# A change to a kernel

A Trainium2 kernel in raw Bass. Each change is traced through the code before it is run; then its result is given, and at the end why.

## The inputs

From the reference program:

~~~python
D_MODEL = 1024
BATCH = 1
SEQ = 256
DEPTH = 2
CHUNK = 64
Q_BLOCK = 128
EPS = 1e-6
NEG_INF = -1e30
GM_WIDTH = 512
GM_GROUPS = 4
GM_CH = GM_WIDTH // GM_GROUPS
GM_SPAN = 128
MLA_HEADS = 4
MLA_Q_RANK = 256
MLA_KV_RANK = 128
MLA_NOPE = 128
MLA_ROPE = 64
MLA_V = 128
ROPE_THETA = 10000.0
DIFF_HEADS = 4
DIFF_HEAD = 64
DIFF_V = 2 * DIFF_HEAD
REL_BUCKETS = 32
REL_MAX_DIST = 128
N_BRANCH = 3
BRANCH_WIDTH = 512
FFN_DENSE = 2816
N_EXPERTS = 8
TOP_K = 2
FFN_EXPERT = 3584
N_DENSE = (DEPTH + 1) // 2
N_MOE = DEPTH // 2
A_COLS = 2 * GM_WIDTH
C_Q_COLS = DIFF_HEADS * 2 * DIFF_HEAD
C_K_COLS = DIFF_HEADS * 2 * DIFF_HEAD
C_V_COLS = DIFF_HEADS * DIFF_V
IN_SIZES = (A_COLS, MLA_Q_RANK, MLA_KV_RANK, MLA_ROPE, C_Q_COLS, C_K_COLS, C_V_COLS)
IN_SPLITS = tuple(int(v) for v in np.cumsum(IN_SIZES)[:-1])
IN_WIDTH = int(sum(IN_SIZES))
kernel_name = 'hybrid_gmlp_mla_diffattn_moe_encoder'
~~~

The reference program's inputs, by name, type and shape:

~~~text
x: float32 [1, 256, 1024]
g_mix: float32 [2, 1024]
w_in: float32 [2, 1024, 3008]
gm_ln_g: float32 [2, 512]
gm_ln_b: float32 [2, 512]
gm_w_s: float32 [2, 4, 128, 128]
gm_b_s: float32 [2, 4, 128]
mla_g_cq: float32 [2, 256]
mla_g_ckv: float32 [2, 128]
mla_w_uq: float32 [2, 256, 768]
mla_w_ukv: float32 [2, 128, 1024]
diff_lq1: float32 [2, 64]
diff_lk1: float32 [2, 64]
diff_lq2: float32 [2, 64]
diff_lk2: float32 [2, 64]
diff_g_sub: float32 [2, 128]
rel_bias: float32 [32, 4]
w_gate: float32 [2, 3, 1024, 1024]
b_gate: float32 [2, 3, 1024]
w_branch: float32 [2, 3, 512, 1024]
w_o: float32 [2, 1024, 1024]
g_ffn: float32 [2, 1024]
ffn_w1: float32 [1, 1024, 2816]
ffn_w3: float32 [1, 1024, 2816]
ffn_w2: float32 [1, 2816, 1024]
moe_router: float32 [1, 1024, 8]
moe_w1: float32 [1, 8, 1024, 3584]
moe_w3: float32 [1, 8, 1024, 3584]
moe_w2: float32 [1, 8, 3584, 1024]
g_final: float32 [1024]
~~~

## The kernel

This version passes the check below. Parts that the changes do not touch are left out, as marked.

~~~python
import math
from contextlib import ExitStack
import concourse.bass as bass
from concourse import mybir
F32 = mybir.dt.float32
F32R = mybir.dt.float32r
I32 = mybir.dt.int32
ALU = mybir.AluOpType
ACT = mybir.ActivationFunctionType
AX = mybir.AxisListType
P = 128
TOKENS, D, DEPTH = 256, 1024, 2
# ... lines 13 to 17 left out
HEADS = 4
GM = 512
QR, KVR, NOPE, ROPE, VD = 256, 128, 128, 64, 128
HD = 64
QC = NOPE + ROPE
CW = QR + KVR + ROPE
FD, FE, NE = 2816, 3584, 8
# ... lines 25 to 33 left out
assert MORE == 1
PLAN = "WLWWL"
LIGHT, CAP = PLAN.count("L") + 1, 64
RANKED = NE - 1
LOOP = len(PLAN)
assert PLAN[0] == "W"
# ... lines 40 to 60 left out
ORDER = [(p, m, q) for p, m in ((0, 0), (0, 1), (1, 0), (1, 1), (0, 2), (2, 0), (2, 1), (1, 2), (3, 0), (3, 1), (2, 2), (3, 2))
         for q in range(pair_units(p))]
UNITS = len(ORDER)
assert UNITS == 42 and pair_width(PAIRS - 1) == 512
def unit_end(p, m):
    return max(n for n, (p2, m2, _) in enumerate(ORDER) if (p2, m2) == (p, m))
# ... lines 67 to 72 left out
RING, EHI, EHI_WORK = 14, 4, 3
EARLY = 2
HI_OF = [n % 4 if n < 36 else (n - 36) % 3 for n in range(UNITS)]
def hi_before(n):
    return max(m - UNITS * (m >= n) for m in range(UNITS) if HI_OF[m] == HI_OF[n]) + 1
# ... lines 78 to 139 left out
def encoder(nc, ins, out):
    ctx = ExitStack()
    with ctx:
# ... lines 143 to 145 left out
        def at(name, offset, shape, dtype=F32):
# ... lines 147 to 149 left out
            assert offset + size <= arena_bytes, name
# ... lines 151 to 186 left out
        def w(name, offset, shape, dtype=F32):
            return at(name, work + offset, shape, dtype)
# ... lines 189 to 204 left out
        zeros = w("zeros", o, [P, D])
        bhi[2], blo[2] = w("chi", o, [P, 4, TOKENS], F32R), w("clo", o + 4096, [P, 4, TOKENS], F32R)
        o += 12288
        sm = w("sm", o, [P, HEADS, SCORE])
        lqk = w("lqk", o + 512, [P, 4, DEPTH * HD])
        rb = w("rb", o + 2560, [BUCKETS, HEADS])
        o += 6144
        pt = [w(f"pt{i}", o + 1536 * i, [P, SCORE]) for i in range(4)]
        vsq = w("vsq", o, [P, NB, 512])
        onehot = w("onehot", o + 2048, [BUCKETS, 2 * TOKENS - 1])
        o += 6144
        qdT = w("qdT", o, [P, HEADS, TOKENS])
        kdT = w("kdT", o + 4096, [P, HEADS, TOKENS])
        merged = w("merged", o, [P, NB, D])
        o += 8192
        wukv = w("wukv", o, [P, HEADS * (NOPE + VD)])
        term = w("term", o, [P, NB, 512])
        o += 4096
        csb = w("csb", o, [P, NB, CW])
        o += 3584
        dv = w("dv", o, [P, NB, 512])
        o += 4096
        cqnT = w("cqnT", o, [P, 2, TOKENS])
        ckvnT = w("ckvnT", o + 2048, [P, TOKENS])
        krr = w("krr", o + 3072, [P, NB, P])
        od = w("od", o, [P, HEADS, NB, P])
        o += 4096
        krT = w("krT", o, [P, TOKENS])
        qt1 = w("qt1", o + 1024, [P, NB, HEADS, ROPE // 2])
        qt2 = w("qt2", o + 2048, [P, NB, HEADS, ROPE // 2])
        qro = w("qro", o + 3072, [P, NB, HEADS, ROPE])
        csq = w("csq", o + 3072, [P, NB, QR + KVR])
        qrT = w("qrT", o + 5120, [P, 2, TOKENS])
        vM = w("vM", o + 7168, [P, NB, 512])
        o += 11264
        wsr = w("wsr", o, [P, 4, P])
        gbias = [w(f"gbias{i}", o + a, [P, 512]) for i, a in enumerate((0, 4096, 6144))]
        wsT = w("wsT", o + 2048, [P, 4, P])
        lng = w("lng", o + 4096, [P, GM])
        lnb = w("lnb", o + 6144, [P, GM])
        rsb = xn[:, 0, 0:TOKENS]
        usb = xn[:, 0, :].rearrange("p (b n) -> p b n", b=NB)
        vsb = xn[:, 1, :].rearrange("p (b n) -> p b n", b=NB)
        o = 57344
        fsil = w("fsil", o, [P, 4, TOKENS])
        fh = w("fh", o + 4096, [P, 4, TOKENS])
        fhi = [w(f"fhi{i}", o + 8192 + 8192 * i, [P, 4, TOKENS], F32R) for i in range(2)]
        flo = [w(f"flo{i}", o + 12288 + 8192 * i, [P, 4, TOKENS], F32R) for i in range(2)]
        ehi = [w(f"ehi{i}", 8192 * i, [P, 2048], F32R) for i in range(EHI_WORK)]
        ehi.append(at("ehi3", over_h, [P, 2048], F32R))
        E_GATES, E_MERGED = 7, 3
        o = 8192 * (RAW + HI)
# ... lines 257 to 263 stand in the diff
        helo = w("helo", o + 4096, [P, KD, SLOT], F32R)
        Gm = w("Gm", o + 8192, [P, NB, SLOT])
        Gg = w("Gg", o + 9216, [P, NB, SLOT])
        GT = w("GT", o + 10240, [SLOT, NB, P])
        o += 11264
        ysb = at("ysb", over_h + 8192, [SLOT, D])
        hid = at("hid", over_h + 12288, [SLOT, PAIR])
        eahi = at("eahi", over_mask, [P, 8, SLOT], F32R)
        xs = xn[:, 0, :]
        ea32 = at("ea32", over_mask, [P, 8, CAP])
        last32 = at("last32", over_xn + 4096, [P, 4, CAP])
        last_hi = at("last_hi", over_xn + 4096, [P, 4, SLOT], F32R)
        last_lo = at("last_lo", over_xn + 6144, [P, 4, SLOT], F32R)
        place[0] = work + o
        lgT = keep("lgT", [NE, TOKENS])
        lg = keep("lg", [P, NB, NE])
        pair = keep("pair", [P, NB, NE * NE])
        pair2 = keep("pair2", [P, NB, NE * NE])
        rank = keep("rank", [P, NB, NE])
        sel = keep("sel", [P, NB, NE])
        ex = keep("ex", [P, NB, NE])
        lmax = keep("lmax", [P, NB])
        lsum = keep("lsum", [P, NB])
        lrec = keep("lrec", [P, NB])
        pos = keep("pos", [P, NB, NE])
        qS = keep("qS", [P, NB, SLOTS + 1])
        gS = keep("gS", [P, NB, SLOTS + 1])
        need = keep("need", [P, NM])
        idx = keep("idx", [P, NM])
        mm = keep("mm", [P, NM, NM])
        pick = keep("pick", [P, EXTRA, NM])
        qm = keep("qm", [P, NB, NE])
        tmp = keep("tmp", [P, EXTRA, NM])
        tmp2 = keep("tmp2", [P, 2, NB, EXTRA, NM])
        meta = keep("meta", [P, SLOTS + 1])
        metai = keep("metai", [P, SLOTS + 1], I32)
        place_of = keep("place_of", [P, RANKED])
        ranks = keep("ranks", [P, RANKED, RANKED])
        by_rank = keep("by_rank", [P, RANKED])
        rank_row = keep("rank_row", [P, RANKED])
        final = keep("final", [P, EXTRA + 1])
        room = keep("room", [P, NE])
        ones = keep("ones", [P, P])
        gfin = keep("gfin", [P, D])
        place[0] = -(-place[0] // 512) * 512
        ealo = keep("ealo", [P, 8, SLOT], F32R)
        he32 = keep("he32", [P, KD, CAP])
        mark = keep("mark", [P, 1])
        counts = keep("counts", [P, NE])
        shift = keep("shift", [P, NE])
        row0 = keep("row0", [P, NE])
# ... lines 315 to 321 left out
        big = [ctx.enter_context(nc.psum_tensor(f"big{i}", [P, 2, 512], F32)) for i in range(2)]
        small = ctx.enter_context(nc.psum_tensor("small", [P, 4, 512], F32))
        def sem(name):
            return ctx.enter_context(nc.semaphore(name))
# ... lines 326 to 361 left out
        qd_ready = sem("qd_ready")
        kd_ready = sem("kd_ready")
        c_ready = sem("c_ready")
        cvar_ready = sem("cvar_ready")
        csd_ready = sem("csd_ready")
        cn_ready = sem("cn_ready")
        dv_ready = sem("dv_ready")
        gelu_v = sem("gelu_v")
        vcen = sem("vcen")
        vss = sem("vss")
        vvar = sem("vvar")
        vsd = sem("vsd")
        v_ready = sem("v_ready")
        gelu_u = sem("gelu_u")
        dmax_ready = sem("dmax_ready")
        dexp_ready = sem("dexp_ready")
        dprob_ready = sem("dprob_ready")
        mmax_ready = sem("mmax_ready")
        mexp_ready = sem("mexp_ready")
        mprob_ready = sem("mprob_ready")
        odss = sem("odss")
        odvar = sem("odvar")
        odsd = sem("odsd")
        odn_ready = sem("odn_ready")
        bh_ready = [sem(f"bh_ready{i}") for i in range(3)]
        gbias_in = [sem(f"gbias_in{i}") for i in range(3)]
        gate_sum = sem("gate_sum")
        gate_done = [sem(f"gate_done{i}") for i in range(2)]
        br_read = [sem(f"br_read{i}") for i in range(2)]
        merged_ready = sem("merged_ready")
        mhi_ready = sem("mhi_ready")
        rsb_made = sem("rsb_made")
        fz_ready = sem("fz_ready")
        fsil_ready = sem("fsil_ready")
        fh_ready = sem("fh_ready")
        fhi_ready = sem("fhi_ready")
        flo_ready = sem("flo_ready")
        router_in = sem("router_in")
        fin_in = sem("fin_in")
        xt_act = sem("xt_act")
        xt_dve = sem("xt_dve")
        lgt_ready = sem("lgt_ready")
        logits_turned = sem("logits_turned")
        logits_done = sem("logits_done")
        counts_read = sem("counts_read")
        lmax_ready = sem("lmax_ready")
        lexp_ready = sem("lexp_ready")
        sel_ready = sem("sel_ready")
        pos_done = sem("pos_done")
        counted = sem("counted")
        first_gather = sem("first_gather")
# ... lines 413 to 419 stand in the diff
        g_ready = sem("g_ready")
        zero_ready = sem("zero_ready")
        zeroed = sem("zeroed")
        rows_ready = sem("rows_ready")
        scattered = sem("scattered")
        xs_in = sem("xs_in")
        y_out = sem("y_out")
        y_left = sem("y_left")
        light_turned = sem("light_turned")
        light_taken = sem("light_taken")
        marked = sem("marked")
        early_in = sem("early_in")
        early_scaled = sem("early_scaled")
        early_added = sem("early_added")
        gg_ready = sem("gg_ready")
        gather_done = sem("gather_done")
        he_ready = sem("he_ready")
        sil_done = sem("sil_done")
        act_done = sem("act_done")
        ahi_ready = sem("ahi_ready")
        alo_ready = sem("alo_ready")
        hid_turned = sem("hid_turned")
        hehi_ready = sem("hehi_ready")
        gt_done = sem("gt_done")
        gt_ready = sem("gt_ready")
        y_ready = sem("y_ready")
        y_half = sem("y_half")
        spread_done = sem("spread_done")
        spread_added = sem("spread_added")
        out_done = sem("out_done")
        skew = nc.dram_tensor("skew", [P, HEADS * (2 * TOKENS - 1)], F32, kind="Internal")
        skew_row = HEADS * (2 * TOKENS - 1)
        bias_line = nc.dram_tensor("bias_line", [HEADS, 2 * TOKENS - 1], F32, kind="Internal")
        xs_all = nc.dram_tensor("xs_all", [slot_row(SLOTS) + SLOT, D], F32, kind="Internal")
        y_all = nc.dram_tensor("y_all", [slot_row(SLOTS), D], F32, kind="Internal")
        w_in, w_gate, w_branch, w_o = ins["w_in"], ins["w_gate"], ins["w_branch"], ins["w_o"]
        def mixer_unit(l, u):
            g = next(g for g in range(MIX_GROUPS) if u in group_units(g))
            j = group_units(g).index(u)
            if g < 6:
                c0 = (DQ0, DK0, C0, DV0, V0, U0)[g]
                cols = CW if g == G_C else 512
                src = w_in[l, 512 * j:512 * j + 512, c0:c0 + cols]
            elif g in G_GATES:
                n, half = divmod(G_GATES.index(g), 2)
                src = w_gate[l, n, 512 * j:512 * j + 512, 512 * half:512 * half + 512]
            elif g in G_BRS:
                n, half = divmod(G_BRS.index(g), 2)
                src = w_branch[l, n, :, 512 * half:512 * half + 512]
            else:
                half = g - G_O
                src = w_o[l, 512 * j:512 * j + 512, 512 * half:512 * half + 512]
            return src.rearrange("(k p) n -> p k n", p=P)
        def ffn_width(f):
            return min(512, FD - 512 * f)
        def ffn_unit(f, m):
            wd = ffn_width(f)
            if m < 4:
                src = ins["ffn_w1" if m < 2 else "ffn_w3"]
                src = src[0, 512 * (m % 2):512 * (m % 2) + 512, 512 * f:512 * f + wd]
            else:
                src = ins["ffn_w2"][0, 512 * f:512 * f + wd, 512 * (m - 4):512 * (m - 4) + 512]
            return src.rearrange("(k p) n -> p k n", p=P)
        units = [(mixer_unit(0, u), 4, CW if u in (4, 5) else 512) for u in range(MIX_UNITS)]
        for f in range(FSTEPS + 1):
            if f < FSTEPS:
                units += [(ffn_unit(f, m), 4, ffn_width(f)) for m in range(4)]
            if f:
                units += [(ffn_unit(f - 1, m), ffn_width(f - 1) // P, 512) for m in (4, 5)]
        assert len(units) == LAYER0_UNITS
        units += [(mixer_unit(1, u), 4, CW if u in (4, 5) else 512) for u in range(MIX_UNITS)]
        NU = len(units)
        def unit_view(t, n):
            p, m, _ = ORDER[n]
            return t[:, :].rearrange("p (k n) -> p k n", n=pair_width(p) if m < 2 else D)
        def hidden_tiles(p):
            if p == PAIRS - 1:
                return last_hi[:, :, :], last_lo[:, :, :]
            return eahi[:, :, :], ealo[:, :, :]
        def light_tiles(p):
            return last32 if p == PAIRS - 1 else ea32
        def light_width(p):
            return pair_width(p) // 2
        def turn_tiles(t):
            p, half = divmod(t, 2)
            part = slice(4 * half, 4 * half + 4)
            hi, lo = hidden_tiles(p)
            return hi[:, part, :], lo[:, part, :]
        def turn_bank(t):
            return 3 if t % 2 or t == HE - 1 else 2
        def ffn_base(f):
            return MIX_UNITS + (6 * f - 2 if f else 0)
        def group_end(l, g):
            return l * LAYER0_UNITS + last_unit(g) + 1
        def bc(ap, axis, shape):
            return ap.unsqueeze(axis).to_broadcast(shape)
        block = ctx.enter_context(nc.Block())
        @block.sync
        def _(sp):
            for b in range(NB):
                sp.dma_start(X[:, b, :], ins["x"][0, b * P:(b + 1) * P, :]).then_inc(x_in[b], 16)
            for u in range(NU):
                src, kt, cols = units[u]
                if u == 3:
                    sp.dma_start(tab[:, P:T_W], ins["table"][:, P:T_W]).then_inc(tab_in, 16)
                if u >= RAW:
                    sp.wait_ge(unit_done, u - RAW + 1)
                if u == 0:
                    sp.dma_start(raw[0][:, 0:2, :], src[:, 0:2, :]).then_inc(first_in, 16)
                    sp.dma_start(raw[0][:, 2:4, :], src[:, 2:4, :]).then_inc(raw_in[0], 16)
# ... lines 530 to 546 stand in the diff
            with sp.Fori(1, last + 1) as s:
                e = sp.value_load(metai[0:1, bass.ds(s, 1)], min_val=0, max_val=NE - 1)
                load_expert(s, e)
            for b in range(NB):
                sp.wait_ge(x_ready, 12 + 2 * b + 2)
                sp.dma_start(out[0, b * P:(b + 1) * P, 512:1024], xn[:, b, 512:1024]).then_inc(out_done, 16)
            sp.wait_ge(out_done, 16 * 2 * NB)
        @block.gpsimd
        def _(pool):
            pool.dma_start(rb[:, :], ins["rel_bias"]).then_inc(rel_in, 16)
            pool.dma_start(onehot[:, :], ins["onehot"]).then_inc(rel_in, 16)
            def gate_bias(l):
                bank, n = nth_use((l, "WS"))
                for i in range(6):
                    if i == 0:
                        pool.wait_ge(filled[bank], n)
                    elif i < 3:
                        pool.wait_ge(v_ready, l + 1)
                    else:
                        pool.wait_ge(gate_sum, 6 * l + i - 2)
                    part = slice(512 * (i % 2), 512 * (i % 2) + 512)
                    row = ins["b_gate"][l, i // 2:i // 2 + 1, part].to_broadcast([P, 512])
                    pool.dma_start(gbias[i % 3][:, :], row).then_inc(gbias_in[i % 3], 16)
            def middle_weights(l):
                row = ins["gm_ln_g"][l:l + 1, :].to_broadcast([P, GM])
                pool.dma_start(lng[:, :], row).then_inc(mix_in, 16)
                row = ins["gm_ln_b"][l:l + 1, :].to_broadcast([P, GM])
                pool.dma_start(lnb[:, :], row).then_inc(mix_in, 16)
                pool.dma_start(wuq[:, :, :], ins["mla_w_uq"][l].rearrange("(k p) n -> p k n", p=P)).then_inc(mix_in, 16)
                pool.dma_start(wukv[:, :], ins["mla_w_ukv"][l]).then_inc(mix_in, 16)
                pool.dma_start(wsr[:, :, :], ins["gm_w_s"][l].rearrange("g p q -> p g q")).then_inc(mix_in, 16)
            pool.wait_ge(raw_in[1], 16)
            for i, name in enumerate(("diff_lq1", "diff_lk1", "diff_lq2", "diff_lk2")):
                src = ins[name].rearrange("(a l) d -> a (l d)", a=1).to_broadcast([P, DEPTH * HD])
                pool.dma_start(lqk[:, i, :], src).then_inc(lqk_in, 16)
            pool.dma_start(rt[:, :, :], ins["moe_router"][0].rearrange("(k p) e -> p k e", p=P)).then_inc(router_in, 16)
            middle_weights(0)
            pool.wait_ge(bias_taken, 1)
            pool.dma_start(bias_line[:, :], tv[:, :]).then_inc(bias_row, 16)
            pool.wait_ge(bias_row, 16)
            line = bass.AP(bias_line, 0, [[0, P], [1, skew_row]])
            pool.dma_start(skew[:, :], line).then_inc(bias_out, 16)
            pool.wait_ge(bias_out, 16)
            width = 2 * TOKENS - 1
            for b, (c, keys) in enumerate(((0, P), (P, TOKENS))):
                src = bass.AP(skew, TOKENS - 1 - b * P, [[skew_row - 1, P], [width, HEADS], [1, keys]])
                pool.dma_start(bmask[:, :, c:c + keys], src).then_inc(bias_in, 16)
            gate_bias(0)
            pool.wait_ge(x_ready, 4)
            pool.memset(zeros[:, :], 0.0).then_inc(zero_ready, 1)
            pool.wait_ge(zero_ready, 1)
# ... lines 598 to 609 left out
            row = ins["g_final"].rearrange("(a d) -> a d", a=1).to_broadcast([P, D])
# ... lines 611 to 614 left out
            for c in range(2):
                for b in range(NB):
                    pool.indirect_dma_start(xs_all[:, :], bass.IndirectOffsetOnAxis(ap=rowi[:, c, b:b + 1], axis=0),
                                            xn[:, b, :], None).then_inc(scattered, 16)
            pool.wait_ge(scattered, 16 * 2 * NB)
            def slot_in(s):
                pool.dma_start(xs, xs_all[bass.ds(slot_row(s), SLOT), :]).then_inc(xs_in, 16)
# ... lines 622 to 642 left out
            with pool.Fori(LOOP + 1, last + 1) as s:
                result_waited(s)
                pool.dma_start(y_all[bass.ds(slot_row(s - 1), SLOT), :], ysb[:, :]).then_inc(y_out, 16)
# ... lines 646 to 648 left out
            for i in range(2 * NB):
# ... lines 650 to 652 left out
                pool.indirect_dma_start(ysb[:, :], None, y_all[:, :],
                                        bass.IndirectOffsetOnAxis(ap=rowi[:, c, b:b + 1], axis=0)).then_inc(early_in, 16)
# ... lines 655 to 675 left out
        def _(act):
# ... lines 677 to 738 left out
            def mixer(l):
# ... lines 740 to 776 left out
                for j in range(2):
                    act.wait_ge(dmax_ready, 2 * l + j + 1)
                    for i in range(4 * j, 4 * j + 4):
                        for b, (c, keys) in enumerate(BLOCK_COLS):
# ... lines 781 to 796 left out
                for h in range(HEADS):
                    for b, (c, keys) in enumerate(BLOCK_COLS):
# ... lines 799 to 806 left out
                copy_small(l, "AT0", pt[0][:, :], SCORE)
                copy_small(l, "AT1", pt[1][:, :], SCORE)
                split_to(u0 + 24)
                copy_small(l, "AT2", pt[2][:, :], SCORE)
                copy_small(l, "AT3", pt[3][:, :], SCORE)
                gate(l, 4)
                split_to(u0 + 25)
                copy_small(l, "PT0", pt[0][:, :], SCORE)
                copy_small(l, "PT1", pt[1][:, :], SCORE)
                for j in range(2):
                    bank, n = nth_use((l, f"AV{j}"))
                    act.wait_ge(freed[bank], n)
                for h in range(HEADS):
                    for b in range(NB):
                        n = 2 * h + b
                        i = act.activation(vsb[:, b, h * P:h * P + P], od[:, h, b, :], ACT.Square, accum_out=st[:, 4, n:n + 1])
                i.then_inc(odss, 1)
                act.wait_ge(odvar, l + 1)
                act.activation(st[:, 6, :], st[:, 5, :], ACT.Sqrt).then_inc(odsd, 1)
                round_small(l, "PV0", flat2(bhi[1][:, 0:2, :]), bh_ready[1])
                copy_small(l, "PT2", pt[2][:, :], SCORE)
                copy_small(l, "PT3", pt[3][:, :], SCORE)
                split_to(u0 + 26)
                round_small(l, "PV1", flat2(bhi[1][:, 2:4, :]), bh_ready[1])
                split_to(u0 + 27)
                if l == 0:
                    act.wait_ge(pcol_ready, 1)
                round_small(l, "DT0", flat2(bhi[2][:, 0:2, :]), bh_ready[2], gsub[:, l:l + 1])
                round_small(l, "DT1", flat2(bhi[2][:, 2:4, :]), bh_ready[2], gsub[:, l:l + 1])
                gate(l, 5)
                for half in range(2):
                    split_to(u0 + 31 + half)
                    for k in (2 * half, 2 * half + 1):
                        round_small(l, f"MT{k}", flat2(hhi[:, 2 * k:2 * k + 2, :]), mhi_ready, 0.5)
                split_to(u0 + MIX_UNITS)
            def dense():
                norm(1, R_FFN, MIX_UNITS)
                for f in range(FSTEPS):
                    b = ffn_base(f)
                    nt = ffn_width(f) // P
                    split_to(b + 4)
                    act.wait_ge(fz_ready, f + 1)
                    act.activation(fsil[:, 0:nt, :], fsil[:, 0:nt, :], ACT.Silu).then_inc(fsil_ready, 1)
                    split_to(b + 6)
                    act.wait_ge(fh_ready, f + 1)
                    act.activation(fhi[f % 2][:, 0:nt, :], fh[:, 0:nt, :], ACT.Copy).then_inc(fhi_ready, 1)
                split_to(LAYER0_UNITS)
            act.dma_start(tab[:, T_ID:T_ID + P], ins["table"][:, T_ID:T_ID + P]).then_inc(ident_in, 16)
            act.dma_start(pcol[:, :], ins["columns"]).then_inc(cols_in, 16)
            act.wait_ge(eps_ready, 1)
            mixer(0)
# ... lines 858 to 864 stand in the diff
            def gathered(s, i):
                act.wait_ge(gather_done, 2 * (s - 1) + i + 1)
                for k in range(4):
                    c = G_ROUTE + 4 * i + k
                    a = act.activation(hehi[:, 4 * i + k, :], gather_place(i, k), ACT.Copy, scale=pcol[:, c:c + 1])
                a.then_inc(hehi_ready, 1)
            def outputs(s):
                act.wait_ge(eunit_done, UNITS * s + UNITS)
                if isinstance(s, int) and is_light(s):
                    act.activation(ysb[:, 0:512], small[:, 0, :], ACT.Copy).then_inc(y_ready, 1)
                else:
                    act.activation(ysb[:, :], flat2(small[0:SLOT, 0:2, :]), ACT.Copy).then_inc(y_ready, 1)
            def turned(s, t):
                act.wait_ge(hid_turned, HE * wides_before(s) + t + 1)
                hi, _ = turn_tiles(t)
                act.activation(hi.rearrange("p a n -> p (a n)"), small[:, turn_bank(t), :], ACT.Copy).then_inc(ahi_ready, 1)
            def slot(s, first=False):
                for n in range(UNITS):
                    if first and n == EHI - 1:
                        act.wait_ge(logits_done, 1)
                    if first and n == EARLY:
                        act.wait_ge(unit_done, NU)
                    if first and n == 5:
                        act.wait_ge(lmax_ready, 1)
                        for b in range(NB):
                            i = act.activation(ex[:, b, :], lg[:, b, :], ACT.Exp, bias=lmax[:, b:b + 1],
                                               scale=nrs[:, 3, b:b + 1])
                        i.then_inc(lexp_ready, 1)
                    if not first or n >= EARLY:
                        unit_hi(s, n)
                    if n == 3 and not first:
                        act.wait_ge(y_out, 16 * s)
                        outputs(s - 1)
                    for p in range(PAIRS):
                        if n == unit_end(p, 0) + 4:
                            act.wait_ge(eunit_done, UNITS * s + unit_end(p, 0) + 1)
                            if p:
                                act.wait_ge(hid_turned, HE * wides_before(s) + 2 * p)
                            act.activation(hid[:, 0:pair_width(p)], flat2(big[0][0:SLOT, :, :])[:, 0:pair_width(p)],
                                           ACT.Silu).then_inc(sil_done, 1)
                    for t in range(HE):
                        if n == TAKEN[t]:
                            if first and t == HE - 1:
                                act.wait_ge(scattered, 16 * 2 * NB)
                            turned(s, t)
                    if n == GATES_TURNED + 2 and first:
                        act.wait_ge(gt_done, 1)
                        act.activation(GT[:, :, :].rearrange("j b t -> j (b t)"), small[0:SLOT, 2, 0:NB * P],
                                       ACT.Copy).then_inc(gt_ready, 1)
                    if n in HE_TAKEN and not (isinstance(s, int) and is_light(s + 1)):
                        act.wait_ge(eunit_done, UNITS * s + unit_end(PAIRS - 1, 1) + 1)
                        gathered(s + 1, HE_TAKEN.index(n))
            def light_slot(s, i, final=False):
                for n in range(UNITS):
# ... lines 919 to 921 left out
                    for p in range(PAIRS):
                        if n == unit_end(p, 0):
                            act.wait_ge(eunit_done, UNITS * s + n + 1)
# ... lines 925 to 928 left out
                        if n == TURNS[2 * p]:
                            act.wait_ge(light_turned, PAIRS * i + p + 1)
                            tiles = light_width(p) // P
                            src = small[:, turn_bank(2 * p), 0:2 * tiles * CAP].rearrange("p (j h t) -> p j h t", j=tiles, h=2)
                            dst = light_tiles(p)[:, 0:2 * tiles, :].rearrange("p (h j) t -> p j h t", h=2)
                            act.activation(dst, src, ACT.Copy).then_inc(light_taken, 1)
                    if n in HE_TAKEN and not final and not (s + 1 < LOOP and is_light(s + 1)):
                        act.wait_ge(eunit_done, UNITS * s + unit_end(PAIRS - 1, 1) + 1)
# ... lines 937 to 979 left out
            act.wait_ge(eunit_done, UNITS * last + UNITS)
# ... lines 981 to 1000 left out
        def _(dve):
            steps = [0]
            def own(ins):
                steps[0] += 1
                ins.then_inc(dve_step, 1)
# ... lines 1006 to 1073 left out
            def diff_scores(l, j):
                for i in range(4 * j, 4 * j + 4):
                    bank = wait_filled(l, f"D{i}")
                    for b, (c, keys) in enumerate(BLOCK_COLS):
# ... lines 1078 to 1084 left out
            def unit_lo(s, n):
                dve.wait_ge(ehi_ready, UNITS * wides_before(s) + n + 1)
                dve.tensor_tensor(elo[n % RING][:, :], eraw[n % RING][:, :],
# ... lines 1088 to 1096 left out
            def mixer(l):
# ... lines 1098 to 1126 left out
                for b in range(NB):
                    for j, (c, n) in enumerate(((0, QR), (QR, KVR))):
# ... lines 1129 to 1147 left out
                for b in range(NB):
                    for j, (c, n) in enumerate(((0, QR), (QR, KVR))):
# ... lines 1150 to 1201 left out
                for b, (c, keys) in enumerate(BLOCK_COLS):
# ... lines 1203 to 1236 left out
                for b, (c, keys) in enumerate(BLOCK_COLS):
# ... lines 1238 to 1321 left out
                if l == 0:
                    for i, g in enumerate((G_O, G_O + 1)):
# ... lines 1324 to 1404 left out
            def gated():
                for j, part in enumerate((qS, gS)):
# ... lines 1407 to 1468 left out
            def extra_places():
# ... lines 1470 to 1472 left out
                for j, part in enumerate((qm[:, :, :], gS[:, :, 0:NE])):
# ... lines 1474 to 1515 left out
            def slot(s, first=False):
                for n in range(UNITS):
# ... lines 1518 to 1530 left out
                    for p in range(PAIRS):
                        if n == unit_end(p, 1) + 3:
                            dve.wait_ge(eunit_done, UNITS * s + unit_end(p, 1) + 1)
# ... lines 1534 to 1540 left out
                    if n in HE_TAKEN:
                        if isinstance(s, int) and is_light(s + 1):
                            light_gathered(s + 1, HE_TAKEN.index(n))
                        elif isinstance(s, int):
# ... lines 1545 to 1548 left out
            def light_gathered(s, i, width=CAP):
# ... lines 1550 to 1553 left out
                src = big[i][:, 1, 0:4 * width].rearrange("p (k t) -> p k t", k=4)[:, :, 0:CAP]
                gain = pcol[:, G_ROUTE + 4 * i:G_ROUTE + 4 * i + 4]
                d = dve.tensor_tensor(he32[:, 4 * i:4 * i + 4, :], src, bc(gain, 2, [P, 4, CAP]), ALU.mult)
                if width == CAP:
                    d.then_inc(he_ready, 1)
            def light_slot(s, final=False):
                for n in range(UNITS):
                    for p in range(PAIRS):
                        if n == unit_end(p, 1):
                            dve.wait_ge(eunit_done, UNITS * s + n + 1)
# ... lines 1564 to 1566 left out
                    if n in HE_TAKEN and not final:
                        to_light = s + 1 < LOOP and is_light(s + 1)
                        if to_light:
                            dve.wait_ge(eunit_done, UNITS * s + unit_end(PAIRS - 1, 1) + 1)
# ... lines 1571 to 1601 left out
        def _(pe):
# ... lines 1603 to 1635 left out
            def token_pair(us, outs, ahi, alo, k0, between):
                for b in range(NB):
                    for half, u in enumerate(us):
# ... lines 1639 to 1688 left out
            def turn(o, src, n=P):
                return pe.transpose(o, src, ident[0:n, 0:n])
# ... lines 1691 to 1716 left out
            def probs_turn(l, use, src):
                bank = take(l, use)
                for c in range(3):
                    i = turn(small[:, bank, c * P:c * P + P], src[:, c * P:c * P + P])
                i.then_inc(filled[bank], 1)
            PIECES = ((0, 0, 0), (1, 0, 1), (1, 1, 2))
            def turn_six(l, use, srcs):
                bank = take(l, use)
                for c, src in enumerate(srcs):
                    i = turn(small[:, bank, c * P:c * P + P], src)
                i.then_inc(filled[bank], 1)
            def diff_products(l, j):
                for i in range(4 * j, 4 * j + 4):
                    bank, h, r = take(l, f"D{i}"), i // 2, HD * (i % 2)
                    for b, (c, keys) in enumerate(BLOCK_COLS):
# ... lines 1732 to 1766 left out
            def mixer(l):
# ... lines 1768 to 1844 left out
                for h in range(HEADS):
                    bank = take(l, f"M{h}")
                    for b, (c, keys) in enumerate(BLOCK_COLS):
                        pe.matmul(small[:, bank, c:c + keys], qnT[:, h, b * P:b * P + P], kT[:, h, 0:keys],
                                  start=b == 0, stop=False, skip_group_check=True)
                for h in range(HEADS):
                    bank, r = nth_use((l, f"M{h}"))[0], ROPE * (h % 2)
                    for b, (c, keys) in enumerate(BLOCK_COLS):
# ... lines 1853 to 1961 left out
            def slot(s, first=False):
                for n in range(UNITS):
# ... lines 1964 to 1967 left out
                    elif not first and n in (0, 2):
# ... lines 1969 to 1971 left out
                    if m == 2:
# ... lines 1973 to 1975 left out
                        elif n == unit_end(0, 2) - 3:
                            pe.wait_ge(counts_read, 1)
                    pe.wait_ge(ehi_ready, UNITS * wides_before(s) + n + 1)
                    hi, lo = unit_view(ehi[HI_OF[n]], n), unit_view(elo[n % RING], n)
# ... lines 1980 to 1982 left out
                    first_t, last_t = (0, KD - 1) if m < 2 else (0 if p == 0 else -1, tiles * q + tiles - 1 if n == UNITS - 1 else -1)
                    def high(half, k):
                        t = tiles * q + k
                        cols = slice(512 * half, 512 * half + 512)
                        return with_high(out[0:SLOT, half, :], xhi[:, t, :], xlo[:, t, :], hi[:, k, cols], t == first_t)
                    def low(half, k):
                        t = tiles * q + k
                        cols = slice(512 * half, 512 * half + 512)
                        return with_low(out[0:SLOT, half, :], xhi[:, t, :], lo[:, k, cols], t == last_t)
                    for k in range(tiles):
                        for half in halves:
                            high(half, k)
                    pe.wait_ge(elo_ready, UNITS * wides_before(s) + n + 1)
                    for k in range(tiles):
                        for half in halves:
                            i = low(half, k)
                    i.then_inc(eunit_done, 1)
                    if n == GATES_TURNED and first:
                        pe.wait_ge(gg_ready, 1)
                        pe.wait_ge(alo_ready, 4)
                        for b in range(NB):
                            i = turn(small[0:SLOT, 2, b * P:b * P + P], Gg[:, b, :])
                        i.then_inc(gt_done, 1)
                    for t in range(HE):
                        if n != TURNS[t]:
                            continue
                        pe.wait_ge(act_done, PAIRS * s + t // 2 + 1)
                        if t == 4 and first:
                            pe.wait_ge(gt_ready, 1)
                        if t == HE - 1:
                            pe.wait_ge(alo_ready, HE * wides_before(s) + HE - 1)
                        for k in range(4):
                            c = 512 * (t % 2) + k * P
                            i = turn(small[:, turn_bank(t), SLOT * k:SLOT * k + SLOT], hid[:, c:c + P], SLOT)
                        i.then_inc(hid_turned, 1)
                    if n == GATHERED:
                        gather(s + 1, CAP if isinstance(s, int) and is_light(s + 1) else SLOT)
            def gather(s, rows):
                pe.wait_ge(xs_in, 16 * s)
                for j in range(2):
                    for k in range(4):
                        i = turn(big[j][:, 1, rows * k:rows * k + rows], xs[0:rows, (4 * j + k) * P:(4 * j + k + 1) * P], rows)
                    i.then_inc(gather_done, 1)
            def light_slot(s, i, final=False):
                for n in range(UNITS):
                    p, m, q = ORDER[n]
                    if n == 0:
                        pe.wait_ge(he_ready, 2 * s)
                    if m < 2 and q == 0 and p:
                        pe.wait_ge((sil_done, act_done)[m], PAIRS * s + p)
                    if m == 2:
# ... lines 2034 to 2040 stand in the diff
                    out, x32 = (big[m][:, 0, :], he32) if m < 2 else (small[:, 0, :], light_tiles(p))
                    def products(k, stop):
                        t = tiles * q + k
                        start = t == 0 and (m < 2 or p == 0)
                        for side in range(2):
                            d = pe.matmul(out[CAP * side:CAP * side + CAP, 0:cols], x32[:, t, :],
                                          raw32[:, k, cols * side:cols * side + cols], start=start, stop=stop)
                        return d
                    for k in range(tiles):
                        d = products(k, k == tiles - 1 and (n == UNITS - 1 or (m < 2 and tiles * q + k == KD - 1)))
                    d.then_inc(eunit_done, 1)
                    for p in range(PAIRS):
                        if n == TURNS[2 * p]:
                            pe.wait_ge(act_done, PAIRS * s + p + 1)
                            for j in range(light_width(p) // P):
                                d = turn(small[:, turn_bank(2 * p), P * j:P * j + P], hid[:, P * j:P * j + P])
                            d.then_inc(light_turned, 1)
                    if n == GATHERED and not final:
                        gather(s + 1, CAP if s + 1 < LOOP and is_light(s + 1) else SLOT)
            pe.wait_ge(g_ready, 1)
            for k in range(KD):
                for b in range(NB):
                    i = pe.matmul(first_place(k), X[:, b, k * P:k * P + P], Gm[:, b, :], start=b == 0, stop=b == NB - 1)
                if k % 2:
                    i.then_inc(first_gather, 1)
            slot(0, first=True)
            for s in range(1, LOOP):
                if is_light(s):
                    light_slot(s, lights_before(s))
                else:
                    slot(s)
            pe.wait_ge(routed, 1)
            last = pe.value_load(metai[0:1, SLOTS:SLOTS + 1], min_val=NE - 1, max_val=SLOTS - 1)
            with pe.Fori(LOOP, last) as s:
                slot(s)
            light_slot(last, LIGHT - 1, final=True)
            for b in range(NB):
                pe.wait_ge(y_half, 1)
                for half in range(2):
                    rows = slice(CAP * half, CAP * half + CAP)
                    pe.matmul(big[half][:, b, :], GT[rows, b, :], ysb[rows, 0:512],
                              start=True, stop=True).then_inc(spread_done, 1)
def constants():
    import numpy as np
    t = np.zeros((P, T_W), np.float32)
    i = np.arange(P)
    t[:, T_ID:T_ID + P] = np.eye(P)
    t[:, T_TRI:T_TRI + P] = i[:, None] < i[None, :]
    t[:, T_IOTA:T_IOTA + SLOT] = np.arange(SLOT)
    e = np.arange(NE)
    t[:, T_LOW:T_LOW + NE * NE] = (e[None, :] < e[:, None]).reshape(-1)
    m = np.arange(NM)
    t[:, T_THR:T_THR + NM] = (m % MORE + 1) * SLOT
    t[:, T_EID:T_EID + NM] = m // MORE
    t[:, T_TRIM:T_TRIM + NM * NM] = (m[None, :] < m[:, None]).reshape(-1)
    inv = np.float32(10000.0) ** (-np.arange(0, ROPE, 2, dtype=np.float32) / np.float32(ROPE))
    ang = np.arange(TOKENS, dtype=np.float32)[:, None] * inv.astype(np.float32)[None, :]
    for b in range(NB):
        c = b * ROPE // 2
        t[:, T_COS + c:T_COS + c + ROPE // 2] = np.cos(ang[b * P:b * P + P])
        t[:, T_SIN + c:T_SIN + c + ROPE // 2] = np.sin(ang[b * P:b * P + P])
    rel = np.arange(2 * TOKENS - 1) - (TOKENS - 1)
    nb = BUCKETS // 2
    exact = nb // 2
    n = np.abs(rel)
    nf = np.maximum(n, 1).astype(np.float32)
    large = exact + (np.log(nf / np.float32(exact)) / np.float32(math.log(MAX_DIST / exact))
                     * np.float32(nb - exact)).astype(np.int32)
    bucket = np.where(rel > 0, nb, 0) + np.where(n < exact, n, np.minimum(large, nb - 1))
    onehot = (np.arange(BUCKETS)[:, None] == bucket[None, :]).astype(np.float32)
    return t, onehot
COLUMNS = ("g_mix", "g_ffn", "mla_g_cq", "mla_g_ckv", "diff_g_sub", "gm_b_s")
NAMES = ("x", "w_in", "gm_ln_g", "gm_ln_b", "gm_w_s", "mla_w_uq",
         "mla_w_ukv", "diff_lq1", "diff_lk1", "diff_lq2", "diff_lk2", "rel_bias", "w_gate", "b_gate",
         "w_branch", "w_o", "ffn_w1", "ffn_w3", "ffn_w2", "moe_router",
         "g_final")
def expert_units(w1, w3, w2):
    import numpy as np
    out = np.empty((NE, UNITS, P, 2048), np.float32)
    for n, (p, m, q) in enumerate(ORDER):
        if m < 2:
            rows = D // pair_units(p)
            block = (w1, w3)[m][0, :, rows * q:rows * q + rows, PAIR * p:PAIR * p + pair_width(p)]
        else:
            r = PAIR * p + 256 * q
# ... lines 2126 to 2132 stand in the diff
    from concourse.bass_utils import run_bass_kernel_spmd
    nc = bacc.Bacc("TRN2", target_bir_lowering=False, num_devices=1)
    arrays = {name: np.ascontiguousarray(inputs[name]) for name in NAMES}
    rows = np.concatenate([np.reshape(inputs[name], (-1, P)) for name in COLUMNS])
    assert rows.shape == (ROWS, P)
    arrays["columns"] = np.ascontiguousarray(rows.T)
    arrays["table"], arrays["onehot"] = constants()
    arrays["experts"] = np.ascontiguousarray(expert_units(*(np.asarray(inputs[n]) for n in ("moe_w1", "moe_w3", "moe_w2"))))
    aps = {name: nc.dram_tensor(name, a.shape, F32, kind="ExternalInput").ap() for name, a in arrays.items()}
    out = nc.dram_tensor("out", (1, TOKENS, D), F32, kind="ExternalOutput").ap()
    encoder(nc, aps, out)
    result = run_bass_kernel_spmd(nc, [arrays], core_ids=[0])
    return result.results[0]["out"]
~~~

## The check

Each version is built for the chip and then run in the instruction-level simulator with its race detector on. The run must end, and the outputs must be finite and agree with the reference within bounds. A version can fail by a data race, a semaphore race, a deadlock, NaN or inf, wrong values, a read of memory that it has not written, or a refusal by the build. The simulator fills memory that was never written with NaN and refuses most reads of bytes that still belong to an earlier tile.

## Change 1, to the kernel above

~~~diff
--- before.py
+++ after.py
@@ -257,7 +257,9 @@
         at_unit = [o + 8192 * i for i in range(E_GATES + E_MERGED)]
         at_unit += [8192 * (EHI_WORK + i) for i in range(RING - E_GATES - E_MERGED)]
         assert at_unit[-1] + 8192 <= o
+        assert all(at_unit[i + 1] == at_unit[i] + 8192 for i in range(0, RING, 2)) and RING % 2 == UNITS % 2 == 0
         eraw = [w(f"eraw{i}", a, [P, 2048]) for i, a in enumerate(at_unit)]
+        epair = [w(f"epair{i}", at_unit[2 * i], [P, 4096]) for i in range(RING // 2)]
         elo = [w(f"elo{i}", a, [P, 2048], F32R) for i, a in enumerate(at_unit)]
         o += 8192 * (E_GATES + E_MERGED)
         hehi = w("hehi", o, [P, KD, SLOT], F32R)
@@ -413,7 +415,7 @@
         first_hehi = sem("first_hehi")
         first_he = sem("first_he")
         routed = sem("routed")
-        eraw_in = [sem(f"eraw_in{i}") for i in range(RING)]
+        epair_in = [sem(f"epair_in{i}") for i in range(RING // 2)]
         ehi_ready = sem("ehi_ready")
         elo_ready = sem("elo_ready")
         eunit_done = sem("eunit_done")
@@ -530,17 +532,17 @@
                     continue
                 sp.dma_start(raw[u % RAW][:, 0:kt, 0:cols], src).then_inc(raw_in[u % RAW], 16)
             def load_expert(s, e, first=False):
-                for n in range(UNITS):
+                for n in range(0, UNITS, 2):
                     if not first or n >= RING:
-                        sp.wait_ge(eunit_done, UNITS * s + (n - RING + 1))
+                        sp.wait_ge(eunit_done, UNITS * s + (n + 1 - RING + 1))
                     elif n == 0:
                         sp.wait_ge(merged_ready, 4 * DEPTH)
-                    elif n == E_GATES:
+                    elif n <= E_GATES < n + 2:
                         sp.wait_ge(freed[3], nth_use((DEPTH - 1, "MT3"))[1])
-                    elif n == E_GATES + E_MERGED:
+                    elif n <= E_GATES + E_MERGED < n + 2:
                         sp.wait_ge(unit_done, NU)
-                    src = ins["experts"][bass.ds(e, 1), n, :, :].rearrange("e p n -> p (e n)")
-                    sp.dma_start(eraw[n % RING][:, :], src).then_inc(eraw_in[n % RING], 16)
+                    src = ins["experts"][bass.ds(e, 1), n // 2, :, :].rearrange("e p n -> p (e n)")
+                    sp.dma_start(epair[n // 2 % (RING // 2)][:, :], src).then_inc(epair_in[n // 2 % (RING // 2)], 16)
             load_expert(0, 0, first=True)
             sp.wait_ge(routed, 1)
             last = sp.value_load(metai[0:1, SLOTS:SLOTS + 1], min_val=NE - 1, max_val=SLOTS - 1)
@@ -858,7 +860,7 @@
             dense()
             mixer(1)
             def unit_hi(s, n):
-                act.wait_ge(eraw_in[n % RING], 16 * (UNITS // RING * s + n // RING + 1))
+                act.wait_ge(epair_in[n // 2 % (RING // 2)], 16 * (UNITS // RING * s + n // RING + 1))
                 if not (isinstance(s, int) and s == 0 and n < EHI):
                     act.wait_ge(eunit_done, UNITS * s + hi_before(n))
                 act.activation(ehi[HI_OF[n]][:, :], eraw[n % RING][:, :], ACT.Copy).then_inc(ehi_ready, 1)
@@ -2034,7 +2036,7 @@
                         pe.wait_ge(light_taken, PAIRS * i + p + 1)
                         if p == 0 and q == 0:
                             pe.wait_ge(y_ready, s)
-                    pe.wait_ge(eraw_in[n % RING], 16 * (UNITS // RING * s + n // RING + 1))
+                    pe.wait_ge(epair_in[n // 2 % (RING // 2)], 16 * (UNITS // RING * s + n // RING + 1))
                     raw32 = unit_view(eraw[n % RING], n)
                     tiles = raw32.shape[1]
                     cols = light_width(p) if m < 2 else 512
@@ -2126,7 +2128,8 @@
             block = w2[0, :, r:r + 256, :]
         block = np.reshape(block, (NE, -1, P, block.shape[-1]))
         out[:, n] = np.reshape(np.swapaxes(block, 1, 2), (NE, P, 2048))
-    return out
+    out = np.swapaxes(np.reshape(out, (NE, UNITS // 2, 2, P, 2048)), 2, 3)
+    return np.reshape(out, (NE, UNITS // 2, P, 4096))
 def kernel(**inputs):
     import numpy as np
     import concourse.bacc as bacc
~~~

### Trace

1. The diff in order.
 - Layout: a new assertion about `at_unit`, and seven new views `epair[i]` of shape [128, 4096] at `at_unit[2*i]`, over the `eraw`/`elo` bytes.
 - Semaphores: fourteen `eraw_in` become seven `epair_in`.
 - Sync queue: `load_expert` steps n by 2, changes the eunit_done threshold and the two first-pass conditions, indexes `experts` with `n // 2`, and writes `epair`.
 - ACT `unit_hi`: waits on the pair semaphore.
 - PE `light_slot`: the same change of wait.
 - Host: `expert_units` returns [NE, 21, 128, 4096].

2. Do the views cover the intended bytes? With E_GATES 7 and E_MERGED 3, `at_unit[0..9]` is o + 8192*i and `at_unit[10..13]` is 24576, 32768, 40960, 49152. The pairs (0,1) to (8,9) are adjacent in the first run, and (10,11) and (12,13) in the second. The break lies between 9 and 10, which is a pair boundary. RING 14 and UNITS 42 are even, so the new assertion holds. One pair takes 4096 * 4 = 16384 bytes: the first 8192 are `eraw[2i]`, the rest `eraw[2i+1]`. The last pair ends at 57344, where `eraw[13]` ended, and pair 4 ends where `eraw[9]` did, so no new bytes are claimed.

3. Does the host put the right data in each half? `out` is [NE, 42, 128, 2048]. The reshape to (NE, 21, 2, 128, 2048) puts units 2j and 2j+1 on axis 2. `np.swapaxes(..., 2, 3)` gives (NE, 21, 128, 2, 2048), and the last reshape sets columns 0..2047 to the even unit and 2048..4095 to the odd. That matches step 2. The DRAM shape follows from `a.shape`, so `ins["experts"][bass.ds(e, 1), n // 2, :, :]` is [1, 128, 4096], and n // 2 runs 0..20. After the rearrange it is [128, 4096], equal to `epair[...][:, :]`.

4. Is the larger DMA legal? Both sides are F32, so HWDGE makes no cast. Each partition row is one contiguous 16 KiB run. The Trainium skill's page on DMA puts the HWDGE limit at 65,535 descriptors per engine; 128 partitions over 16 engines with such runs come nowhere near it, nor does a row reach the 64 KiB length of which it warns.

5. First pass, slots not yet used. Previously n = 0 waited for merged_ready, n = 7 for freed[3] and n = 10 for unit_done. Now n = 0 waits `merged_ready, 4 * DEPTH`. For n = 2 and 4 neither chained test holds. For n = 6, `6 <= 7 < 8` holds: the wait on freed[3] stands before a DMA that writes units 6 and 7, so unit 7's bytes stay guarded and unit 6 is merely later. For n = 8, `8 <= 7` is false, and `8 <= 10 < 10` is false. For n = 10, `10 <= 10 < 12` holds and unit_done reaches NU before bytes 24576 to 40960 are overwritten. n = 12 follows on the same queue after that wait. No guard is lost.

6. Could the later unit 6 close a cycle? It needs freed[3] for MT3, whose consumer on ACT is `round_small(l, "MT{k}")` in `mixer(1)`. ACT reaches unit 6 in `slot(0, first=True)` behind `if first and n == EARLY: act.wait_ge(unit_done, NU)`, after the mixer. Units 0 and 1, the early ones, come with the first pair, which waits only for merged_ready as before. Units 2 to 5 also precede the freed[3] wait. MT3's rounding does not need unit 6, nor does the later DVE step that raises freed[3], so the order is acyclic.

7. Reuse thresholds. For n = 14, s = 0 the wait is `eunit_done >= 14 + 1 - 14 + 1 = 2`: units 0 and 1, exactly the two overwritten, are done. For n = 40 it is 28, and units 26 and 27 occupy slots 12 and 13, the target of pair 20 % 7 = 6. For s = 1, n = 0 it is 42 - 12 = 30: units 28 and 29 of slot 0, in ring slots 0 and 1. The same arithmetic serves the Fori with a runtime s, whose first value is 1, so no threshold turns negative.

8. Does eunit_done cover all readers of both halves? In a wide slot PE signals on the last `low` product, after `elo_ready`, which follows DVE's subtraction of `ehi` from `eraw`, which follows `ehi_ready` from ACT. In a light slot only PE reads, and its last product signals. PE matmuls complete in program order according to the Trainium skill's TensorE page, so a count through the odd unit also covers the even one.

9. Semaphore values. Each pair buffer is filled 42 / 14 = 3 times per slot, +16 each. For n = 0 and 1, s = 0 the consumer waits for 16 on epair_in[0]; for n = 14 and 15, index 7 % 7 = 0, it waits for 32; for n = 41, index 20 % 7 = 6, 16*(0 + 2 + 1) = 48. For s = 1, n = 0: 16*(3 + 0 + 1) = 64, the fourth fill. Counts match. Might two DMAs on one semaphore be in flight, letting partial increments satisfy a wait? The next fill of a pair is issued only after both units' eunit_done, which follows completion of the earlier fill and its waits. One fill per semaphore is therefore outstanding.

10. Does a wait one pair wide stall the ring? Loading n, n+1 needs n-13 finished, while ACT, DVE and PE need only already loaded units to reach n-13. For the s = 1 start, unit 29 of slot 0 does not depend on slot 1 data. The load can always proceed, with up to 14 units resident.

11. Remaining names. In printed lines every `eraw_in` is replaced: `unit_hi` and the PE light wait; DVE's `unit_lo` hangs on ehi_ready. Left-out lines cannot be checked for another use. Seven semaphores fewer adds no pressure.

12. Weighing: the riskiest access is the 16 KiB write over slots 6 and 7 and over recycled pairs. The first is ordered by the `n <= E_GATES < n + 2` wait, the second by `UNITS * s + (n + 1 - RING + 1)`. Layout, data order and counts agree, with no fault found. The forecast is that the version should pass.

Verdict before the run: it passes the check (chance of passing: 94 in 100).

### Result

The version read memory that it had not written, or went out of bounds.

~~~text
RuntimeError: Attempt to read data for sbuf tensor eraw0_142 (id: 100) accessed memory that's potentially conflicting with
  - epair0_156 (line 151, 
~~~

## Trying a fix

The message says that a read through `eraw0_142` met bytes conflicting with `epair0_156`; its list is cut after "line 151,". `eraw0` and `epair0` are separate tensors placed by `w` at `at_unit[0]`. The change sends the load to `epair[0]`, so its bytes belong to `epair0`, but ACT's `unit_hi` still reads `eraw[0]`, the likely reader here. Order and bytes are right; the tensor named is wrong. The added `epair` line set this off. `unit_lo` in DVE and `raw32` in PE repeat the slip on every unit. The readers must name the tensor that the DMA writes. Making `eraw[i]` a half of `epair[i // 2]` at its definition mends all of them, and keeps one DMA per pair.

~~~diff
--- before.py
+++ after.py
@@ -259,6 +259,6 @@
         assert at_unit[-1] + 8192 <= o
         assert all(at_unit[i + 1] == at_unit[i] + 8192 for i in range(0, RING, 2)) and RING % 2 == UNITS % 2 == 0
-        eraw = [w(f"eraw{i}", a, [P, 2048]) for i, a in enumerate(at_unit)]
         epair = [w(f"epair{i}", at_unit[2 * i], [P, 4096]) for i in range(RING // 2)]
+        eraw = [epair[i // 2][:, 2048 * (i % 2):2048 * (i % 2) + 2048] for i in range(RING)]
         elo = [w(f"elo{i}", a, [P, 2048], F32R) for i, a in enumerate(at_unit)]
         o += 8192 * (E_GATES + E_MERGED)
~~~

Each `eraw[i]` now selects 2048 columns of the tensor that the DMA writes, at the same bytes as before, and slicing or rearranging it has precedents in `xs` and `usb`. No count or space grows. The remaining risk is `elo[i]`, which takes half of a pair while the other half is still to be read; that is harmless if ownership goes by bytes. A left-out use of `eraw` could also need a tensor. Passing is likely. Chance of passing: 82 in 100.

The patched version passed the check.

The run confirms that reads through slices of `epair` are accepted, also with `elo` over half a pair; it was not run on a chip. Addresses, data and waits stay the same, so the patch quiets the check without altering what the program does, and gives up nothing. "The added `epair` line set this off" is imprecise: the declaration writes nothing; the changed `sp.dma_start(epair[...` does. The reader was marked as likely, and the cut message does not settle it.

## Why change 1 failed

The rule comes from the stated check: for most reads, bytes have to be read under the tensor that last wrote them, and equal addresses do not make two tensors one. Before the change the DMA wrote `eraw[n % RING]` itself, and `elo`, over the same bytes, is written by DVE before PE reads it. From the code a chip would not be harmed by this fault: both names resolve to the same address, and the pair semaphore orders the read after the load. The address rests on the offsets passed to `w`, since the body of `at` is left out.

The trace in hindsight. Step 1 went wrong in calling the `epair` tensors "seven new views". The addresses in step 2 are right, but it took over the word "views" and asked only about bytes. Yet `w` calls `at` with a new name, a shape and an offset, and the message names `eraw0_142` and `epair0_156` apart, so each is its own tensor. Step 11 searched for left-over uses of `eraw_in` and never asked who now writes `eraw`.

The arithmetic in steps 3, 7 and 9 recounts correctly: the host's halves, thresholds 2, 28 and 30, and counts 16, 32, 48 and 64. Step 12's "no fault found" weighed layout, order, data and counts, but not which tensor owns the bytes, so its forecast inherits the error of step 1.

To carry over. When a load is moved to a new tensor placed over existing buffers, list every remaining read of the old names and check that the last write of those bytes before it goes through the same tensor. In this simulator matching addresses and a correct semaphore do not suffice for most reads through another tensor; with the same semaphore, a read through a slice of the written tensor is accepted.
